# A change to a kernel

A Trainium2 kernel in Tile. Each change is traced through the code before it is run; then its result is given, and at the end why.

## The inputs

From the reference program:

~~~python
D_MODEL = 1024
BATCH = 1
SEQ = 256
DEPTH = 2
MEM_LEN = 256
HEAD_DIM = D_MODEL // 16
H_NA = 6
H_DIL = 6
H_MEM = 4
W_NA = H_NA * HEAD_DIM
W_DIL = H_DIL * HEAD_DIM
W_MEM = H_MEM * HEAD_DIM
MIX_WIDTH = W_NA + W_DIL + W_MEM
IN_WIDTH = 3 * W_NA + 3 * W_DIL + W_MEM
GRID_W = 64
NA_KH = 8
NA_KW = 16
NA_QROWS = 2
RPB_H = 2 * NA_KH - 1
RPB_W = 2 * NA_KW - 1
DIL_CFG = ((128, 1), (512, 4), (2048, 16))
DIL_QBLOCK = 128
ROPE_THETA = 10000.0
D_FF = 2816
N_EXPERTS = 8
TOP_K = 2
D_FF_EXPERT = 3584
MOE_BLOCK = 256
N_DENSE = (DEPTH + 1) // 2
N_MOE = DEPTH // 2
RMS_EPS = 1e-6
NEG_INF = -1e30
kernel_name = "hybrid_na_dilated_mem_moe_encoder"
_drawn_inputs = setup_inputs
def setup_inputs(seed: int = 0) -> dict:
    key = jax.random.key(seed)
    ks = jax.random.split(key, 24)
    f32 = jnp.float32
    def nrm(k, shape, scale):
        return jax.random.normal(k, shape, f32) * scale
    def gain(k, shape):
        return 1.0 + 0.05 * jax.random.normal(k, shape, f32)
    return {
        "x": nrm(ks[0], (BATCH, SEQ, D_MODEL), 1.0),
        "mem": nrm(ks[1], (BATCH, MEM_LEN, D_MODEL), 1.0),
        "g_attn": gain(ks[2], (DEPTH, D_MODEL)),
        "w_in": nrm(ks[3], (DEPTH, D_MODEL, IN_WIDTH), D_MODEL ** -0.5),
        "g_qk_na": gain(ks[4], (DEPTH, 2, HEAD_DIM)),
        "rpb_na": nrm(ks[5], (DEPTH, H_NA, RPB_H, RPB_W), 0.1),
        "g_qk_dil": gain(ks[6], (DEPTH, 2, HEAD_DIM)),
        "g_mem": gain(ks[7], (DEPTH, D_MODEL)),
        "w_mem_kv": nrm(ks[8], (DEPTH, D_MODEL, 2 * W_MEM), D_MODEL ** -0.5),
        "g_qk_mem": gain(ks[9], (DEPTH, 2, HEAD_DIM)),
        "g_out": gain(ks[10], (DEPTH, MIX_WIDTH)),
        "w_out": nrm(ks[11], (DEPTH, MIX_WIDTH, D_MODEL), MIX_WIDTH ** -0.5),
        "g_ffn": gain(ks[12], (DEPTH, D_MODEL)),
        "w_gate_dense": nrm(ks[13], (N_DENSE, D_MODEL, D_FF), D_MODEL ** -0.5),
        "w_up_dense": nrm(ks[14], (N_DENSE, D_MODEL, D_FF), D_MODEL ** -0.5),
        "w_down_dense": nrm(ks[15], (N_DENSE, D_FF, D_MODEL), D_FF ** -0.5),
        "w_router": nrm(ks[16], (N_MOE, D_MODEL, N_EXPERTS), D_MODEL ** -0.5),
        "w_gate_moe": nrm(ks[17], (N_MOE, N_EXPERTS, D_MODEL, D_FF_EXPERT), D_MODEL ** -0.5),
        "w_up_moe": nrm(ks[18], (N_MOE, N_EXPERTS, D_MODEL, D_FF_EXPERT), D_MODEL ** -0.5),
        "w_down_moe": nrm(ks[19], (N_MOE, N_EXPERTS, D_FF_EXPERT, D_MODEL), D_FF_EXPERT ** -0.5),
    }
def setup_inputs(seed=0):
    import zlib
    import numpy as np
    out = dict(_drawn_inputs(seed))
    spreads = {}
    factors = {}
    for name, (base, spread) in spreads.items():
        noise = np.random.default_rng([zlib.crc32(name.encode()), seed]).standard_normal(out[name].shape)
        drawn = base * np.exp(spread * noise) if base else spread * noise
        out[name] = __import__('jax').numpy.asarray(drawn.astype(out[name].dtype))
    for name, factor in factors.items():
        out[name] = (out[name] * factor).astype(out[name].dtype)
    return out
~~~

## The kernel

This version passes the check below. Parts that the changes do not touch are left out, as marked.

~~~python
import math
from contextlib import ExitStack
import concourse.bass as bass
import concourse.tile as tile
from concourse import mybir
from concourse._compat import with_exitstack
F32 = mybir.dt.float32
F32R = mybir.dt.float32r
BF16 = mybir.dt.bfloat16
I32 = mybir.dt.int32
AF = mybir.ActivationFunctionType
ALU = mybir.AluOpType
AX = mybir.AxisListType
D = 1024
T = 256
KT = D // 128
NT = T // 128
HD = 64
H_NA, H_DIL, H_MEM = 6, 6, 4
W_NA, W_DIL, W_MEM = H_NA * HD, H_DIL * HD, H_MEM * HD
GRID_W = 64
ROWS = T // GRID_W
NA_KH, NA_KW = 8, 16
RPB_H, RPB_W = 2 * NA_KH - 1, 2 * NA_KW - 1
DFF = 2816
NE = 8
DFE = 3584
EPS = 1e-6
CAP = 128
NEG = -1e30
C_ID, C_MADD, C_ROPE, C_LNC = 0, 128, 192, 448
C_IOTA = C_LNC + 2 * T
C_LT, C_NUM, C_ROWS, C_TRI, C_END = C_IOTA + 128, C_IOTA + 192, C_IOTA + 200, C_IOTA + 206, C_IOTA + 334
@with_exitstack
def encoder_kernel(ctx: ExitStack, tc: tile.TileContext, a: dict, consts: bass.AP, out: bass.AP):
    nc = tc.nc
    PSUM = bass.MemoryType.PSUM
    SPL, AHEAD = 3, 2
    const = ctx.enter_context(tc.tile_pool(name="const", bufs=1, reuse_waits="tile"))
    h = const.tile([128, NT, D], F32, name="h")
    cs = const.tile([128, 128], F32, name="cs")
    ones = const.tile([128, 1], F32, name="ones")
    gt = const.tile([128, 72], F32, name="gt")
    gq8 = const.tile([128, 8], F32, name="gq8")
# ... lines 45 to 47 left out
    G_ATTN, G_MEM, G_OUT, G_FFN, G_NA, G_QM = 0, 16, 32, 48, 64, 68
    groups = []
    raws = [const.tile([128, 2048], F32, name=f"raw{i}") for i in range(3)]
    his = [const.tile([128, 2048], F32R, name=f"whi{i}", tag=f"whi{i}") for i in range(SPL)]
    los = [const.tile([128, 2048], F32R, name=f"wlo{i}", tag=f"wlo{i}") for i in range(SPL)]
    slots, sent = [], [None]
    raw, spl, whole, free, once = {}, {}, list(raws), [], []
    pos_ = {"dma": 0, "split": 0, "use": 0, "end": 1 << 30, "most": 1 << 30}
    def wmat(ap, c0, n, kk=4):
        v = ap.rearrange("(k p) n -> p k n", p=128)
        return [v[:, i:i + kk, c0:c0 + n] for i in range(0, KT, kk)]
    def wrows(ap, k0, k1):
        v = ap.rearrange("(k p) n -> p k n", p=128)
        return [v[:, i:min(i + 2, k1), :] for i in range(k0, k1, 2)]
    def shaped(t, g):
        return t[:, :g.shape[1] * g.shape[2]].rearrange("p (a b) -> p a b", a=g.shape[1])
    def load(dst, src):
        with tc.issue_after(sent[0]) if sent and sent[0] else ExitStack():
            dma = nc.sync.dma_start(dst, src)
        if sent:
            sent[0] = dma.ins
    def halves(t):
        return [t[:, :1024], t[:, 1024:]]
# ... lines 71 to 84 left out
    def issue_split(engine=None):
# ... lines 86 to 88 left out
        slot = (his[i % SPL], los[i % SPL]) if i < n_dense else slots[(i - n_dense) % len(slots)]
        hi, lo = (shaped(x, g) for x in slot)
# ... lines 91 to 98 left out
        if any(t is x for x in once):
# ... lines 100 to 103 left out
        else:
            raw[i] = t
    def next_group(ahead=None):
        i = pos_["use"]
        if ahead is None:
            ahead = AHEAD if i < n_dense else len(slots) - 1
        while pos_["split"] < min(len(groups), i + 1 + ahead, pos_["most"]):
            issue_split()
        pos_["use"] += 1
        return spl.pop(i)
    def more_raw(tag):
        for i in range(2):
            whole.append(const.tile([128, 2048], F32, name=f"raw{tag}{i}", tag=f"{tag}{i}"))
        fill()
    def released(i):
        free.append(raw.pop(i))
        fill()
    O_DIL, O_MEM = 3 * W_NA, 3 * W_NA + 3 * W_DIL
# ... lines 122 to 124 left out
    for l in range(2):
# ... lines 126 to 129 left out
        for c0, n in proj_cols:
# ... lines 131 to 134 left out
        if l == 0:
            groups += wmat(a["w_mem_kv"][1], 0, W_MEM, 8)
            for c0, n in ffn_chunks:
                kk = 8 if n <= 256 else 4
                groups += wmat(a["w_gate_dense"][0], c0, n, kk) + wmat(a["w_up_dense"][0], c0, n, kk)
            groups += wrows(a["w_down_dense"][0], 0, DFF // 128)
    n_dense = len(groups)
    def expert_groups(e, chunks, pairs=False):
        wg, wu = ([v.rearrange("e (k p) n -> p (e k) n", p=128) for v in (a[nm][0, bass.ds(e, 1)],)][0]
                  for nm in ("w_gate_moe", "w_up_moe"))
        wd = a["w_down_moe"][0, bass.ds(e, 1)].rearrange("e (k p) n -> p (e k) n", p=128)
        res = []
        for i, c in enumerate(chunks):
            c0 = c * 512
            ks = range(0, KT, 2)
            order = [(w, k) for k in ks for w in (wg, wu)] if pairs else [(w, k) for w in (wg, wu) for k in ks]
            res += [w[:, k:k + 2, c0:c0 + 512] for w, k in order]
            for b in chunks[max(i - 1, 0):i] + (chunks[-1:] if c == chunks[-1] else []):
                res += [wd[:, k:k + 1, :] for k in range(4 * b, 4 * b + 4)]
        return res
    NCH = DFE // 512
    groups += expert_groups(0, list(range(NCH)))
    def mm3(ps, xs, ws, start, stop):
        (xh, xl), (wh, wl) = xs, ws
        nc.tensor.matmul(ps, xh, wh, start=start, stop=False)
        nc.tensor.matmul(ps, xh, wl, start=False, stop=False)
        return nc.tensor.matmul(ps, xl, wh, start=False, stop=stop).ins
    def rsqrt(pool, dst, src, scale, n):
        shape = [128] + (n if isinstance(n, list) else [n])
        xv, y, t = (pool.tile(shape, F32, name=f"rs_{v}{math.prod(shape)}", tag=f"rs_{v}", bufs=2) for v in "xyt")
        E = nc.vector
        E.tensor_scalar(xv, src, scale, EPS, op0=ALU.mult, op1=ALU.add)
        E.tensor_scalar(y.bitcast(I32), xv.bitcast(I32), -0.5, float(0x5F3759DF), op0=ALU.mult, op1=ALU.add)
        for i in range(3):
            E.tensor_tensor(t, y, y, op=ALU.mult)
            E.scalar_tensor_tensor(t, t, -0.5, xv, op0=ALU.mult, op1=ALU.mult)
            E.scalar_tensor_tensor(dst if i == 2 else y, t, 1.5, y, op0=ALU.add, op1=ALU.mult)
    def row_rstd(pool, dst, src):
        ss = pool.tile([128, NT, 2], F32, name="ss", bufs=2)
        for part in range(4):
            last = square(pool.tile([128, D // 2], F32, name="junk"), ss, src, part)
        rstd_of(pool, dst, ss)
        return last
    def square(junk, ss, src, part):
        q, t = divmod(part, NT)
        return nc.scalar.activation(junk, src[:, t, q * 512:q * 512 + 512], AF.Square, accum_out=ss[:, t, q:q + 1]).ins
    def rstd_of(pool, dst, ss):
        nc.vector.tensor_tensor(ss[:, :, 0], ss[:, :, 0], ss[:, :, 1], op=ALU.add)
        rsqrt(pool, dst, ss[:, :, 0], 1.0 / D, NT)
    def gcol(base, l, k):
        return gt[:, base + 8 * l + k:base + 8 * l + k + 1]
    def dense():
        st = ExitStack()
        with st:
            dp = st.enter_context(tc.tile_pool(name="dense", bufs=1))
            psum = st.enter_context(tc.tile_pool(name="densep", bufs=1, space=PSUM))
            cd = dp.tile([128, C_IOTA - C_MADD], F32, name="cd")
            mh1 = const.tile([128, KT, T], F32R, name="mh1", tag="m0")
            ml1 = const.tile([128, KT, T], F32R, name="ml1", tag="m1")
            vm = [dp.tile([128, NT, W_MEM], F32, name=f"vm{l}") for l in range(2)]
            kmT = [dp.tile([128, 2, T], F32, name=f"kmT{l}") for l in range(2)]
            rs_m = dp.tile([128, NT], F32, name="rs_m")
# ... lines 197 to 201 left out
            warm = dp.tile([128, 1], F32, name="warm")
            nc.scalar.activation(warm, ones, AF.Exp)
            def bank(tag, bufs):
                return psum.tile([128, 512], F32, name=tag, tag=tag, bufs=bufs)
            def acc():
                return bank("acc", 3)
            def sbank():
                return bank("s", 2)
            def tr():
                return bank("tr", 2)
            def transposed(src, dst_h, dst_l, gbase, l):
                for k in range(KT):
                    pt = (sbank if k % 2 else tr)()
                    for t in range(NT):
                        nc.tensor.transpose(pt[:, t * 128:(t + 1) * 128], src[:, t, k * 128:(k + 1) * 128], ident)
                    g = gcol(gbase, l, k)
                    last = nc.scalar.activation(dst_h[:, k, :], pt[:, :T], AF.Copy, scale=g)
                    nc.vector.scalar_tensor_tensor(dst_l[:, k, :], pt[:, :T], g, dst_h[:, k, :].bitcast(F32),
                                                   op0=ALU.mult, op1=ALU.subtract)
                return tc.issue_after(last.ins)
# ... lines 222 to 235 left out
            def head_norm(pool, src, n, between=None):
                v = src.rearrange("p t (h d) -> p t h d", d=HD)
                sq = pool.tile([128, NT, 6, HD], F32, name="hn_sq", tag="hn", bufs=2)[:, :, :n]
                ss = pool.tile([128, NT, 6], F32, name="hn_ss", bufs=2)[:, :, :n]
                rs = pool.tile([128, NT, 6], F32, name="hn_rs", bufs=2)[:, :, :n]
                nc.scalar.activation(sq, v, AF.Square)
                nc.vector.reduce_sum(ss, sq, axis=AX.X)
                rsqrt(pool, rs, ss, 1.0 / HD, [NT, n])
                if between:
                    between()
                nc.vector.tensor_tensor(v, v, rs[:, :, :, None].to_broadcast([128, NT, n, HD]), op=ALU.mult)
            def to_heads(dst, src, c0, scale):
                pt = tr()
                for t in range(NT):
                    nc.tensor.transpose(pt[:, t * 128:(t + 1) * 128], src[:, t, c0:c0 + 128], ident)
                if scale is None:
                    nc.scalar.activation(dst, pt[:, :T], AF.Copy)
                else:
                    nc.scalar.activation(dst, pt[:, :T], AF.Copy, scale=scale)
            def mem_keys(pool, l, xh, xl):
                km = pool.tile([128, NT, W_MEM], F32, name="km", tag="q_mem")
                def done(t, ps):
                    nc.scalar.activation(km[:, t, :], ps[:, :W_MEM], AF.Copy, scale=rs_m[:, t:t + 1])
                project(xh, xl, W_MEM, done)
                head_norm(pool, km, H_MEM)
                return km
            def mem_turn(l, km):
                for j in range(2):
                    to_heads(kmT[l][:, j, :], km, j * 128, gt[:, G_QM + 2 * l + 1:G_QM + 2 * l + 2])
            def mem_values(l, xh, xl):
                def done(t, ps):
                    nc.scalar.activation(vm[l][:, t, :], ps[:, :W_MEM], AF.Copy, scale=rs_m[:, t:t + 1])
                return project(xh, xl, W_MEM, done)
            def attention_layer(l):
                with ExitStack() as sa:
                    ap = sa.enter_context(tc.tile_pool(name=f"attn{l}", bufs=1, reuse_waits="tile"))
                    wk = ap
                    uh = const.tile([128, KT, T], F32R, name="uh", tag="u0")
                    ul = const.tile([128, KT, T], F32R, name="ul", tag="u1")
                    qk_dil = ap.tile([128, NT, 2 * W_DIL], F32, name="qk_dil")
                    qk_na = ap.tile([128, NT, 2 * W_NA], F32, name="qk_na")
                    v_dil = ap.tile([128, NT, W_DIL], F32, name="v_dil")
                    v_na = ap.tile([128, NT, W_NA], F32, name="v_na")
                    qTd = ap.tile([128, 3, T], F32, name="qTd")
                    kTd = ap.tile([128, 3, T], F32, name="kTd")
                    qmT = ap.tile([128, 2, T], F32, name="qmT")
                    rope = ap.tile([128, 2, NT, 2, HD], F32, name="rope")
                    gdil = ap.tile([128, 2, HD], F32, name="gdil")
                    rs_u = ap.tile([128, NT], F32, name="rs_u")
                    rs_o = ap.tile([128, 3, NT], F32, name="rs_o")
                    if l == 0:
                        mt = ap.tile([128, NT, D], F32, name="mt", tag="bias")
                        mh = ap.tile([128, KT, T], F32R, name="mh", tag="oh")
                        ml = ap.tile([128, KT, T], F32R, name="ml", tag="ol")
                        grow = ap.tile([72, 128], F32, name="grow", tag="sq", bufs=3)
# ... lines 291 to 312 left out
                    win = [ap.tile([128, H_NA // 2, span], F32, name=f"win{i}", tag=f"win{i}") for i in range(2)]
# ... lines 314 to 330 left out
                    bias = ap.tile([128, H_NA, 2 + ROWS, GRID_W], F32, name="bias", tag="bias")
# ... lines 332 to 341 left out
                    qT = ap.tile([128, 3, T], F32, name="qT", tag="win0")
                    kT = ap.tile([128, 3, T], F32, name="kT", tag="win1")
                    oh = ap.tile([128, KT, T], F32R, name="oh", tag="oh")
                    ol = ap.tile([128, KT, T], F32R, name="ol", tag="ol")
                    sqs = {}
                    def attend(grp, pr, qT, kT, v, biases):
                        po, pTs = bank("o", 1), []
                        for j in range(2):
# ... lines 350 to 354 left out
                            mn = wk.tile([128, NT], F32, name="mn", bufs=4)
                            ls = wk.tile([128, NT], F32, name="ls", bufs=4)
                            p = wk.tile([128, NT, T], F32, name="p", bufs=3)
# ... lines 358 to 380 left out
                            pT = wk.tile([128, NT, T], F32, name="pT", bufs=2)
# ... lines 382 to 389 left out
                        sq = wk.tile([128, T], F32, name="sq", tag="sq", bufs=3)
# ... lines 391 to 398 left out
                    def group_rstd(grp, width):
                        pss = bank("o", 1)
                        for t in range(NT):
                            nc.tensor.matmul(pss[:, t:t + 1], sqs[grp][:, t * 128:(t + 1) * 128], ones,
                                             start=True, stop=True)
                        rsqrt(wk, rs_o[:, grp, :], pss[:, :NT], 1.0 / width, NT)
                    def out_proj(grp, b0, banks):
                        banks, c0 = list(banks), 0
                        while c0 < D:
# ... lines 408 to 419 left out
                            c0 += n
                    def cols(dst, c0, n):
                        def done(t, ps):
                            nc.scalar.activation(dst[:, t, c0:c0 + n], ps[:, :n], AF.Copy, scale=rs_u[:, t:t + 1])
                        project(uh, ul, n, done)
                    def na_bias(hd):
                        return [bias[:, hd, 2 - 2 * t:2 - 2 * t + ROWS].rearrange("p a b -> p (a b)")
                                for t in range(NT)]
                    def dil_bias(hd):
                        return [lnc[:, t, :] for t in range(NT)]
                    for s in range(2):
                        cols(qk_dil, s * W_DIL, W_DIL)
                        x = qk_dil.rearrange("p t (s h d) -> p t s h d", s=2, d=HD)[:, :, s]
                        def turned():
                            t1 = wk.tile([128, NT, H_DIL, HD], F32, name="rp1", tag="hn", bufs=2)
                            rb = [rope[:, s, :, i, None, :].to_broadcast([128, NT, H_DIL, HD]) for i in range(2)]
                            nc.gpsimd.tensor_tensor(t1, x, rb[1], op=ALU.mult)
                            nc.vector.tensor_tensor(x, x, rb[0], op=ALU.mult)
                            hf = HD // 2
                            nc.vector.tensor_tensor(x[..., :hf], x[..., :hf], t1[..., hf:], op=ALU.add)
                            nc.vector.tensor_tensor(x[..., hf:], x[..., hf:], t1[..., :hf], op=ALU.add)
# ... lines 441 to 453 left out
                    q_mem = ap.tile([128, NT, W_MEM], F32, name="q_mem", tag="q_mem")
# ... lines 455 to 476 left out
            def dense_ffn():
                with ExitStack() as sf:
                    fp = sf.enter_context(tc.tile_pool(name="ffn", bufs=1, reuse_waits="tile"))
                    NF = DFF // 128
                    uh = const.tile([128, KT, T], F32R, name="uh", tag="u0")
                    ul = const.tile([128, KT, T], F32R, name="ul", tag="u1")
                    rs = fp.tile([128, NT], F32, name="rs")
# ... lines 484 to 486 left out
                    hTh = fp.tile([128, NF, T], F32R, name="hTh", tag="hTh")
                    hTl = fp.tile([128, NF, T], F32R, name="hTl", tag="hTl")
                    for c0, n in ffn_chunks:
# ... lines 490 to 492 left out
                        def keep(t, ps):
                            gu.append(ps)
                        project(uh, ul, n, keep)
                        sg = [fp.tile([128, 512], F32, name="sg", bufs=2)[:, :n] for _ in range(NT)]
# ... lines 497 to 500 left out
                        for t in range(NT):
                            hc = fp.tile([128, 512], F32, name="hc", bufs=2)[:, :n]
# ... lines 503 to 529 left out
    def moe():
        with ExitStack() as st:
            mp = st.enter_context(tc.tile_pool(name="moe", bufs=1, reuse_waits="tile"))
            psum = st.enter_context(tc.tile_pool(name="moep", bufs=1, space=PSUM, reuse_waits="tile"))
            for i in range(RAW_MOE):
                whole.append(mp.tile([128, 2048], F32, name=f"rawm{i}"))
# ... lines 536 to 540 left out
            slots.append(halves(const.tile([128, 2048], F32R, name="wlast", tag=f"whi{b}")))
            def tr():
                return psum.tile([128, 512], F32, name="tr", bufs=2)
            def cb():
                return psum.tile([128, 512], F32, name="cb", bufs=2)
            ss = mp.tile([128, NT, 2], F32, name="ss")
            rs = mp.tile([128, NT], F32, name="rs")
            cm = mp.tile([128, C_TRI - C_IOTA], F32, name="cm")
            load(cm, consts[:, C_IOTA:C_TRI])
            tri = mp.tile([128, 128], F32, name="tri", tag="th", bufs=2)
            load(tri, consts[:, C_TRI:])
            hg = mp.tile([128, NT, D], F32, name="hg")
            gf = a["g_ffn"][1]
            load(hg[:, 1, :], bass.AP(tensor=gf.tensor, offset=gf.offset, ap=[[0, 128], [1, D]]))
            wr = mp.tile([128, KT, 32], F32, name="wr", tag="sg", bufs=2)
            padded = nc.gpsimd.memset(wr, 0.0)
            load(wr[:, :, :NE], a["w_router"][0].rearrange("(k p) e -> p k e", p=128))
            acc = mp.tile([128, 2048], F32, name="once")
            free.append(mp.tile([128, 1024], F32, name="rawh"))
# ... lines 560 to 562 left out
            phTs = [mp.tile([128, T], F32R, name=f"phT{i}") for i in range(3)]
            yh = mp.tile([128, 2, 512], F32R, name="yh", tag="yh")
            yl = mp.tile([128, 2, 512], F32R, name="yl", tag="yl")
# ... lines 566 to 568 left out
            whole.append(const.tile([128, 2048], F32, name="rawlast", tag=f"wlo{b}"))
            fill()
            junk = mp.tile([128, 512], F32, name="junk", tag="th", bufs=2)
# ... lines 572 to 578 left out
            hTs = [mp.tile([128, 4, T], F32, name=f"hT{i}", tag=f"x2{i}") for i in range(2)]
            more = psum.tile([128, 2, 512], F32, name="y", bufs=1)
# ... lines 581 to 592 left out
            pl = psum.tile([128, 512], F32, name="gu", bufs=2)
# ... lines 594 to 596 left out
            lgT = mp.tile([128, T], F32, name="lgT", tag="ph")
            def busy(ins, n):
                idle = psum.tile([128, 2, 512], F32, name="y", bufs=1)
                with tc.issue_after(ins):
                    for _ in range(n):
                        nc.tensor.matmul(idle[:, 0, :T], hTs[0][:, 0, :128], hTs[0][:, 0, :], start=True, stop=True)
# ... lines 603 to 606 left out
            lg = mp.tile([128, NT, NE], F32, name="lg")
# ... lines 608 to 612 left out
            first = mp.tile([128, NT, NE], F32, name="first")
            rank0 = mp.tile([128, NT], F32, name="rank0")
            selb0 = mp.tile([128, NT], BF16, name="selb0")
# ... lines 616 to 619 left out
            trib = mp.tile([128, 128], BF16, name="trib", tag="sg", bufs=2)
            oneb = mp.tile([128, 128], BF16, name="oneb", tag="tl", bufs=2)
            nc.vector.tensor_copy(trib, tri)
            nc.vector.memset(oneb, 1.0)
            def places(sel, n):
                pp = tr()
                nc.tensor.matmul(pp[:, 0:n], trib, sel[0], start=True, stop=True)
                nc.tensor.matmul(pp[:, n:2 * n], trib, sel[1], start=True, stop=False)
                nc.tensor.matmul(pp[:, n:2 * n], oneb, sel[0], start=False, stop=True)
                nc.tensor.matmul(pp[:, 2 * n:3 * n], oneb, sel[0], start=True, stop=False)
                return pp, nc.tensor.matmul(pp[:, 2 * n:3 * n], oneb, sel[1], start=False, stop=True)
            pp, placed = places([selb0[:, t:t + 1] for t in range(NT)], 1)
            busy(placed.ins, 1)
            pos0 = mp.tile([128, NT], F32, name="pos0")
            nc.vector.tensor_tensor(pos0, rank0, pp[:, :NT], op=ALU.add)
            regs = mp.tile([128, 2 * NE], I32, name="regs")
            nc.vector.tensor_copy(regs[:, 0:1], pp[:, NT:NT + 1])
            xs = [[mp.tile([128, KT, CAP], F32R, name=f"x{i}{j}", tag=f"x{i}{j}") for j in range(2)] for i in range(3)]
            posS = mp.tile([128, NT, NE], F32, name="posS")
            gateS = mp.tile([128, NT, NE], F32, name="gateS")
            def one_hot(col, io, w=CAP):
                ph = mp.tile([128, NT, CAP], F32, name="ph", tag="ph")
                shape = [128, NT, CAP // w, w]
                nc.vector.tensor_tensor(ph.rearrange("p t (a b) -> p t a b", b=w),
                                        io[:, None, None, :w].to_broadcast(shape),
                                        (pos if col == 0 else posS)[:, :, col:col + 1, None].to_broadcast(shape),
                                        op=ALU.is_equal)
                return ph
            def turn_hot(ph, dst):
                pt = tr()
                for t in range(NT):
                    nc.tensor.transpose(pt[:, t * 128:(t + 1) * 128], ph[:, t, :], ident)
                nc.scalar.activation(dst, pt[:, :T], AF.Copy)
            def gather(col, first, slot, bank, between=None):
                io = cm[:, :128]
                if first:
                    io = mp.tile([128, 128], F32, name="io2", tag="eqm")
                    nc.vector.tensor_scalar(io, cm[:, :128], float(first), None, op0=ALU.add)
                at = pos0[:, :, None] if col == 0 else posS[:, :, col:col + 1]
                ph = mp.tile([128, NT, CAP], F32, name="ph", tag="ph")
                for t in range(NT):
                    last = nc.vector.tensor_scalar(ph[:, t, :], io, at[:, t], rs[:, t:t + 1], op0=ALU.is_equal,
                                                   op1=ALU.mult)
                xh, xl = xs[slot]
                for q in range(2):
                    px = bank().rearrange("p (k c) -> p k c", k=4)
                    for k in range(4):
                        kk = q * 4 + k
                        for t in range(NT):
                            nc.tensor.matmul(px[:, k, :], hg[:, t, kk * 128:(kk + 1) * 128], ph[:, t, :],
                                             start=t == 0, stop=t == NT - 1)
                    if between and q == 0:
                        got = between(last.ins)
                    d = xh[:, q * 4:q * 4 + 4, :]
                    nc.scalar.activation(d, px, AF.Copy)
                    nc.vector.tensor_tensor(xl[:, q * 4:q * 4 + 4, :], px, d.bitcast(F32), op=ALU.subtract)
                if slot == 2 or col == 1:
                    turn_hot(one_hot(col, io), phTs[slot])
                return got if between else None
            m1 = mp.tile([128, NT], F32, name="m1")
            gtm = mp.tile([128, NT, NE, NE], F32, name="gtm")
            eqm = mp.tile([128, NT, NE, NE], F32, name="eqm")
            rank = mp.tile([128, NT, NE], F32, name="rank")
            sel = mp.tile([128, NT, NE], F32, name="sel")
            selb = mp.tile([128, NT, NE], BF16, name="selb")
# ... lines 685 to 687 left out
            def choices(ins):
                with tc.issue_after(ins):
                    nc.vector.tensor_tensor(gtm, lj, li, op=ALU.is_gt)
                    nc.vector.tensor_tensor(eqm, lj, li, op=ALU.is_equal)
                    nc.vector.tensor_tensor(eqm, eqm, lt[:, None].to_broadcast([128, NT, NE, NE]), op=ALU.mult)
                    nc.vector.tensor_tensor(gtm, gtm, eqm, op=ALU.add)
                    nc.vector.reduce_sum(rank, gtm, axis=AX.X)
                    nc.vector.tensor_scalar(selb, rank, 1.5, None, op0=ALU.is_lt)
                    nc.vector.tensor_scalar(sel, rank, 1.5, None, op0=ALU.is_lt)
                    nc.vector.reduce_max(m1, lg, axis=AX.X)
                return places([selb[:, t, :] for t in range(NT)], NE)[0]
            pp = gather(0, 0, 0, cb, choices)
            pos = mp.tile([128, NT, NE], F32, name="pos")
            nc.vector.scalar_tensor_tensor(pos.rearrange("p t e -> p (t e)"), sel.rearrange("p t e -> p (t e)"),
                                           -1024.0, pp[:, :2 * NE], op0=ALU.mult, op1=ALU.add)
            cnt = mp.tile([128, NE], F32, name="cnt")
            nc.vector.tensor_copy(cnt, pp[:, 2 * NE:3 * NE])
            gate = mp.tile([128, NT, NE], F32, name="gate")
            gs = mp.tile([128, NT], F32, name="gs")
# ... lines 707 to 714 left out
            nc.vector.tensor_tensor(gate, gate, gs[:, :, None].to_broadcast([128, NT, NE]), op=ALU.mult)
            def take(y):
                for q in range(2):
                    nc.scalar.activation(yh[:, q, :], y[q], AF.Copy)
                for q in range(2):
                    nc.vector.tensor_tensor(yl[:, q, :], y[q], yh[:, q, :].bitcast(F32), op=ALU.subtract)
            def combine(col, slot, bank):
                for q in range(2):
                    for t in range(NT):
                        pc = bank()
                        ts = slice(t * 128, t * 128 + 128)
                        pq = phTs[slot][:, ts]
                        nc.tensor.matmul(pc, pq, yh[:, q, :], start=True, stop=False)
                        nc.tensor.matmul(pc, pq, yl[:, q, :], start=False, stop=True)
                        hv = h[:, t, q * 512:q * 512 + 512]
                        nc.vector.scalar_tensor_tensor(hv, pc, gateS[:, t, col:col + 1], hv, op0=ALU.mult, op1=ALU.add)
            yacc = [once[i].rearrange("p (q n) -> p q n", q=2) for i in range(2)]
            def segment(seg, mode, before, after):
                pos_["end"] = pos_["use"] + 12 * len(seg[2])
                if isinstance(mode, int):
                    small_segment(seg, mode, before, after)
                else:
                    for i in range(pos_["use"], pos_["split"]):
                        if i in raw:
                            released(i)
                    split_segment(seg, mode, before, after)
                while pos_["split"] < min(len(groups), pos_["end"] + len(slots) - 1):
                    issue_split()
                assert pos_["use"] == pos_["end"]
            def small_segment(seg, w, before, after):
# ... lines 745 to 747 left out
                xr = mp.tile([128, KT, 64], F32, name="xr", tag="tl", bufs=2)[:, :, :w]
                for q in range(2):
                    ks = slice(q * 4, q * 4 + 4)
                    nc.gpsimd.tensor_tensor(xr[:, ks, :], xs[slot][0][:, ks, :w].bitcast(F32),
                                            xs[slot][1][:, ks, :w].bitcast(F32), op=ALU.add)
                y = psum.tile([128, 2, 512], F32, name="y", bufs=1)[:, 0, :n]
                for i in range(pos_["use"], pos_["split"]):
                    spl.pop(i)
                def take_raw(many):
                    i = pos_["use"]
                    pos_["use"] += many
                    return list(range(i, i + many)), [shaped(raw[j], groups[j]) for j in range(i, i + many)]
                def gate_up():
                    ps = psum.tile([128, 512], F32, name="gu", bufs=2)[:, :n]
                    for ks in ([0, 1], [2, 3], [4, 5], [6, 7]) if paired[col] else ([0, 1, 2, 3, 4, 5, 6, 7],):
                        taken, v = take_raw(len(ks))
                        half = len(ks) // 2
                        for k in ks:
                            for j in range(ng):
                                m, c0 = j * n // 512, j * n % 512
                                nc.tensor.matmul(ps[j * w:j * w + w, :], xr[:, k, :],
                                                 v[m * half + (k - ks[0]) // 2][:, k % 2, c0:c0 + n],
                                                 start=k == 0, stop=k == KT - 1)
                            if k % 2 and len(ks) == KT:
                                released(taken.pop(0))
                        for i in taken:
                            released(i)
                    t = mp.tile([128, 512], F32, name="sg", bufs=2)[:, :n]
                    nc.scalar.copy(t, ps)
                    return t
                def turn(t):
                    nf = n // 128
                    pt = tr().rearrange("p (f c) -> p f c", f=4)[:, :nf, :]
                    for f in range(nf):
                        nc.tensor.transpose(pt[:, f, :], t[:, f * 128:(f + 1) * 128], ident)
                    s = mp.tile([128, 4, 64], F32, name="hs", tag="th", bufs=2)[:, :nf, :]
                    nc.scalar.activation(s, pt[:, :, :64], AF.Silu)
                    nc.vector.tensor_tensor(s, pt[:, :, 64:], s, op=ALU.mult)
                    return [s[:, f % nf, f // nf * w:f // nf * w + w] for f in range(4)]
                def down(s, first, last):
                    for f in range(4):
                        taken, v = take_raw(1)
                        for j in range(ng):
                            nc.tensor.matmul(y[j * w:j * w + w, :], s[f], v[0][:, 0, j * n:j * n + n],
                                             start=first and f == 0, stop=last and f == 3)
                        released(taken[0])
                s = None
                for c in chunks:
                    t = gate_up()
                    for col_, slot_, v in before[chunks.index(c):][:1]:
                        if v:
                            take(v)
                        combine(col_, slot_, cb)
                    if c == 0:
                        turn_hot(one_hot(col, cm[:, :128], w), phTs[slot])
                    if s is not None:
                        down(s, c == chunks[1], False)
                    s = turn(t)
                    if c == chunks[-1]:
                        for g in after:
                            gather(*g, cb)
                        pos_["split"] = pos_["end"]
                down(s, len(chunks) == 1, True)
                rows = [cm[:, 198 + ng + j:199 + ng + j] for j in range(ng)]
                hi, lo = ([v.rearrange("p q c -> p (q c)")[:, j * n:j * n + n] for j in range(ng)] for v in (yh, yl))
                for j in range(ng):
                    nc.scalar.activation(hi[j], y, AF.Copy, scale=rows[j])
                for j in range(ng):
                    nc.vector.scalar_tensor_tensor(lo[j], y, rows[j], hi[j].bitcast(F32), op0=ALU.mult,
                                                   op1=ALU.subtract)
            def split_segment(seg, mode, before, after):
                col, slot, chunks, final = seg
                tiles = [slot, 2] if mode == "two" else [slot]
                bank = tr if mode == "two" else cb
                if mode == "two" and col != 1:
                    gather(col, CAP, 2, bank)
                y0 = psum.tile([128, 2, 512], F32, name="y", bufs=1)
                y = [[y0[:, q, :] for q in range(2)]]
                if mode == "two":
                    y.append([cb() for _ in range(2)])
                def turn(hc):
                    pt = tr().rearrange("p (f c) -> p f c", f=4)
                    for f in range(4):
                        nc.tensor.transpose(pt[:, f, :], hc[:, f * 128:(f + 1) * 128], ident)
                    th = mp.tile([128, 4, 128], F32R, name="th", bufs=2)
                    tl = mp.tile([128, 4, 128], F32R, name="tl", bufs=2)
                    nc.scalar.activation(th, pt, AF.Copy)
                    nc.vector.tensor_tensor(tl, pt, th.bitcast(F32), op=ALU.subtract)
                    return th, tl
                def gate_up():
                    hcs = [mp.tile([128, 512], F32, name="sg", bufs=2) for _ in tiles]
                    ps = {}
                    def part(m, kg, i, w):
                        if i == 0 and kg == 0:
                            ps[m] = [psum.tile([128, 512], F32, name="gu", bufs=2) for _ in tiles]
                        x = xs[tiles[i]]
                        for k in range(2):
                            kk = kg * 2 + k
                            mm3(ps[m][i], (x[0][:, kk, :], x[1][:, kk, :]), (w[0][:, k, :], w[1][:, k, :]),
                                kk == 0, kk == KT - 1)
                        if kg == 3 and m == 0:
                            nc.scalar.activation(hcs[i], ps[m][i], AF.Silu)
                        elif kg == 3:
                            nc.vector.tensor_tensor(hcs[i], ps[m][i], hcs[i], op=ALU.mult)
                    if mode == "two":
                        for kg in range(4):
                            w = next_group()
                            for i in range(2):
                                part(0, kg, i, w)
                        ws = [next_group(len(slots) - 1 - kg) for kg in range(4)]
                        for i in range(2):
                            for kg in range(4):
                                part(1, kg, i, ws[kg])
                            if len(chunks) == 1:
                                hcs[i] = turn(hcs[i])
                    else:
                        for gi in range(8):
                            m, kg = (gi % 2, gi // 2) if paired[col] else (gi // 4, gi % 4)
                            part(m, kg, 0, next_group())
                    return hcs
                def down(ths, first, last):
                    for f in range(4):
                        wh, wl = next_group()
                        for i, (th, tl) in enumerate(ths):
                            for q in range(2):
                                sl = slice(q * 512, q * 512 + 512)
                                mm3(y[i][q], (th[:, f, :], tl[:, f, :]), (wh[:, 0, sl], wl[:, 0, sl]),
                                    first and f == 0, last and f == 3)
                ths = None
                for c in chunks:
                    hcs = gate_up()
                    for col_, slot_, v in before[chunks.index(c):][:1]:
                        if v:
                            take(v)
                        combine(col_, slot_, bank)
                    if c == 0 and col != 1:
                        turn_hot(one_hot(col, cm[:, :128]), phTs[slot])
                    if ths is not None:
                        down(ths, c == chunks[1], False)
                    ths = hcs if mode == "two" and len(chunks) == 1 else [turn(hc) for hc in hcs]
                    if c == chunks[-1]:
                        for g in after:
                            gather(*g, bank)
                down(ths, len(chunks) == 1, True)
                for i in reversed(range(len(tiles))):
                    v = y[i]
                    if col == 1:
                        for q in range(2):
                            if chunks[0] == 0:
# ... lines 897 to 913 left out
            rk = mp.tile([128, NE], F32, name="rk")
            perm = mp.tile([128, NE, NE], F32, name="perm", tag="sg", bufs=2)
            srt = mp.tile([128, NT, NE, NE], F32, name="srt", tag="gtm")
            tie = mp.tile([128, NE, NE], F32, name="tie", tag="eqm")
# ... lines 918 to 939 left out
            plan = [((0, 0, every, True), [(2, 0, 1)]),
# ... lines 941 to 953 left out
                    ((3, 1, every, True), [(4, 0, 1)]),
                    ((1, 0, [6], True), []),
                    ((4, 1, every, True), [])]
            for seg, _ in plan[1:]:
                groups.extend(expert_groups(ids[seg[0] - 1], seg[2], paired[seg[0]]))
            before = []
            def states():
                return [dict(raw), dict(spl), list(free), dict(pos_)]
            sent.clear()
            for seg, after in plan:
                saved, left = states(), []
                def arm(mode):
                    for d, v in zip((raw, spl, free, pos_), saved):
                        d.clear()
                        d.extend(v) if isinstance(d, list) else d.update(v)
                    segment(seg, mode, before if seg[3] else [], after)
                    left.append([[(k, id(v)) for k, v in sorted(raw.items())], sorted(spl), [id(v) for v in free],
                                 dict(pos_)])
# ... lines 972 to 974 left out
                def choose(modes):
                    if len(modes) == 1:
                        return arm(modes[0][0])
                    with tc.If(n > modes[0][1]) as br:
                        arm(modes[0][0])
                    with br.Else():
                        choose(modes[1:])
                choose(modes)
                assert all(x == left[0] for x in left), left
                if seg[3]:
                    before = [(*seg[:2], None)] + ([(1, 2, [yacc[1][:, q, :] for q in range(2)])] if col == 1 else [])
            combine(*before[0][:2], cb)
            ov = out.rearrange("b (t p) d -> p (b t) d", p=128)
            for q in range(2):
                for t in range(NT):
                    sl = slice(q * 512, q * 512 + 512)
                    nc.sync.dma_start(ov[:, t, sl], h[:, t, sl])
    RAW_MOE = 3
# ... lines 993 to 995 left out
_INS = ["x", "mem", "g_attn", "w_in", "g_qk_na", "rpb_na", "g_qk_dil", "g_mem", "w_mem_kv", "g_qk_mem",
# ... lines 997 to 1007 left out
    col = p % GRID_W
# ... lines 1009 to 1028 left out
def kernel(**inputs):
# ... lines 1030 to 1036 left out
    for name in _INS:
# ... lines 1038 to 1040 left out
        args[name] = nc.dram_tensor(f"in_{name}_dram", x.shape, _mybir.dt.from_np(x.dtype), kind="ExternalInput").ap()
    cat = [_np.asarray(inputs[nm]).reshape(16, 128) for nm in ("g_attn", "g_mem", "g_out", "g_ffn")]
    for nm in ("g_qk_na", "g_qk_mem"):
        cat.append(_np.tile(_np.asarray(inputs[nm]).reshape(4, HD), (1, 2)))
    arrays["gains_dram"] = _np.ascontiguousarray(_np.concatenate(cat))
    args["gains"] = nc.dram_tensor("gains_dram", (72, 128), F32, kind="ExternalInput").ap()
    arrays["consts_dram"] = _constants()
    consts = nc.dram_tensor("consts_dram", (128, C_END), F32, kind="ExternalInput").ap()
    out = nc.dram_tensor("out_dram", (1, T, D), F32, kind="ExternalOutput").ap()
# ... lines 1050 to 1054 left out
~~~

## The check

Each version is built for the chip and then run in the instruction-level simulator with its race detector on. The run must end, and the outputs must be finite and agree with the reference within bounds. A version can fail by a data race, a semaphore race, a deadlock, NaN or inf, wrong values, a read of memory that it has not written, or a refusal by the build. The simulator fills memory that was never written with NaN and refuses most reads of bytes that still belong to an earlier tile. Tile gives a tile its slot at its first write; tiles of one tag take their slots in the order in which the code first writes them, while other ready work may be reordered; a deadlock over slots is found when the kernel is built.

## Change 1, to the kernel above

~~~diff
--- before.py
+++ after.py
@@ -139,7 +139,7 @@
                 groups += wmat(a["w_gate_dense"][0], c0, n, kk) + wmat(a["w_up_dense"][0], c0, n, kk)
             groups += wrows(a["w_down_dense"][0], 0, DFF // 128)
     n_dense = len(groups)
-    def expert_groups(e, chunks, pairs=False):
+    def expert_groups(e, chunks, pairs=False, by_columns=False):
         wg, wu = ([v.rearrange("e (k p) n -> p (e k) n", p=128) for v in (a[nm][0, bass.ds(e, 1)],)][0]
                   for nm in ("w_gate_moe", "w_up_moe"))
         wd = a["w_down_moe"][0, bass.ds(e, 1)].rearrange("e (k p) n -> p (e k) n", p=128)
@@ -148,9 +148,13 @@
             c0 = c * 512
             ks = range(0, KT, 2)
             order = [(w, k) for k in ks for w in (wg, wu)] if pairs else [(w, k) for w in (wg, wu) for k in ks]
-            res += [w[:, k:k + 2, c0:c0 + 512] for w, k in order]
-            for b in chunks[max(i - 1, 0):i] + (chunks[-1:] if c == chunks[-1] else []):
-                res += [wd[:, k:k + 1, :] for k in range(4 * b, 4 * b + 4)]
+            both = [w[:, k:k + 2, c0:c0 + 512] for w, k in order]
+            before, this = ([wd[:, k:k + 1, :] for k in range(4 * b, 4 * b + 4)] for b in (c - 1, c))
+            last = c == chunks[-1]
+            if by_columns and last:
+                this = [wd[:, 4 * c:4 * c + 4, k:k + 256] for k in range(0, D, 256)]
+                both, before = before, both
+            res += both + (before if i else []) + (this if last else [])
         return res
     NCH = DFE // 512
     groups += expert_groups(0, list(range(NCH)))
@@ -728,6 +732,32 @@
                         nc.tensor.matmul(pc, pq, yl[:, q, :], start=False, stop=True)
                         hv = h[:, t, q * 512:q * 512 + 512]
                         nc.vector.scalar_tensor_tensor(hv, pc, gateS[:, t, col:col + 1], hv, op0=ALU.mult, op1=ALU.add)
+            ov = out.rearrange("b (t p) d -> p (b t) d", p=128)
+            ends = []
+            def finish(c, y, row):
+                x = xs[c // 2 * 2][c % 2].rearrange("p k c -> p (k c)")
+                hi, lo = x[:, :256], x[:, 256:512]
+                if row is None:
+                    nc.scalar.activation(hi, y, AF.Copy)
+                    nc.vector.tensor_tensor(lo, y, hi.bitcast(F32), op=ALU.subtract)
+                else:
+                    nc.scalar.activation(hi, y, AF.Copy, scale=row)
+                    nc.vector.scalar_tensor_tensor(lo, y, row, hi.bitcast(F32), op0=ALU.mult, op1=ALU.subtract)
+                ends.append((c, hi, lo))
+                if c:
+                    store(*ends.pop(0))
+                if c == 3:
+                    store(*ends.pop(0))
+            def store(c, hi, lo):
+                col, slot = plan[-1][0][:2]
+                pc = cb()
+                for t in range(NT):
+                    pq, pv = phTs[slot][:, t * 128:t * 128 + 128], pc[:, t * 256:t * 256 + 256]
+                    nc.tensor.matmul(pv, pq, hi, start=True, stop=False)
+                    nc.tensor.matmul(pv, pq, lo, start=False, stop=True)
+                    hv = h[:, t, c * 256:c * 256 + 256]
+                    nc.vector.scalar_tensor_tensor(hv, pv, gateS[:, t, col:col + 1], hv, op0=ALU.mult, op1=ALU.add)
+                    nc.sync.dma_start(ov[:, t, c * 256:c * 256 + 256], hv)
             yacc = [once[i].rearrange("p (q n) -> p q n", q=2) for i in range(2)]
             def segment(seg, mode, before, after):
                 pos_["end"] = pos_["use"] + 12 * len(seg[2])
@@ -750,6 +780,8 @@
                     ks = slice(q * 4, q * 4 + 4)
                     nc.gpsimd.tensor_tensor(xr[:, ks, :], xs[slot][0][:, ks, :w].bitcast(F32),
                                             xs[slot][1][:, ks, :w].bitcast(F32), op=ALU.add)
+                last_of_all = seg is plan[-1][0]
+                rows = [cm[:, 198 + ng + j:199 + ng + j] for j in range(ng)]
                 y = psum.tile([128, 2, 512], F32, name="y", bufs=1)[:, 0, :n]
                 for i in range(pos_["use"], pos_["split"]):
                     spl.pop(i)
@@ -784,6 +816,23 @@
                     nc.scalar.activation(s, pt[:, :, :64], AF.Silu)
                     nc.vector.tensor_tensor(s, pt[:, :, 64:], s, op=ALU.mult)
                     return [s[:, f % nf, f // nf * w:f // nf * w + w] for f in range(4)]
+                def down_columns(s):
+                    z = psum.tile([128, 512], F32, name="gu", bufs=2)
+                    for c in range(4):
+                        taken, v = take_raw(1)
+                        j, c0 = c * 256 // n, c * 256 % n
+                        for f in range(4):
+                            nc.tensor.matmul(z[j * w:j * w + w, c0:c0 + 256], s[f], v[0][:, f, :],
+                                             start=f == 0, stop=f == 3)
+                        released(taken[0])
+                        finish(c, z[:, c0:c0 + 256], rows[j])
+                def take_parts():
+                    hi, lo = ([v.rearrange("p q c -> p (q c)")[:, j * n:j * n + n] for j in range(ng)] for v in (yh, yl))
+                    for j in range(ng):
+                        nc.scalar.activation(hi[j], y, AF.Copy, scale=rows[j])
+                    for j in range(ng):
+                        nc.vector.scalar_tensor_tensor(lo[j], y, rows[j], hi[j].bitcast(F32), op0=ALU.mult,
+                                                       op1=ALU.subtract)
                 def down(s, first, last):
                     for f in range(4):
                         taken, v = take_raw(1)
@@ -793,6 +842,9 @@
                         released(taken[0])
                 s = None
                 for c in chunks:
+                    if last_of_all and c == chunks[-1]:
+                        down(s, c == chunks[1], True)
+                        take_parts()
                     t = gate_up()
                     for col_, slot_, v in before[chunks.index(c):][:1]:
                         if v:
@@ -800,23 +852,22 @@
                         combine(col_, slot_, cb)
                     if c == 0:
                         turn_hot(one_hot(col, cm[:, :128], w), phTs[slot])
-                    if s is not None:
+                    if last_of_all and c == chunks[-1]:
+                        combine(col, slot, cb)
+                    elif s is not None:
                         down(s, c == chunks[1], False)
                     s = turn(t)
                     if c == chunks[-1]:
                         for g in after:
                             gather(*g, cb)
                         pos_["split"] = pos_["end"]
+                if last_of_all:
+                    return down_columns(s)
                 down(s, len(chunks) == 1, True)
-                rows = [cm[:, 198 + ng + j:199 + ng + j] for j in range(ng)]
-                hi, lo = ([v.rearrange("p q c -> p (q c)")[:, j * n:j * n + n] for j in range(ng)] for v in (yh, yl))
-                for j in range(ng):
-                    nc.scalar.activation(hi[j], y, AF.Copy, scale=rows[j])
-                for j in range(ng):
-                    nc.vector.scalar_tensor_tensor(lo[j], y, rows[j], hi[j].bitcast(F32), op0=ALU.mult,
-                                                   op1=ALU.subtract)
+                take_parts()
             def split_segment(seg, mode, before, after):
                 col, slot, chunks, final = seg
+                last_of_all = seg is plan[-1][0]
                 tiles = [slot, 2] if mode == "two" else [slot]
                 bank = tr if mode == "two" else cb
                 if mode == "two" and col != 1:
@@ -875,6 +926,9 @@
                                     first and f == 0, last and f == 3)
                 ths = None
                 for c in chunks:
+                    if last_of_all and c == chunks[-1]:
+                        down(ths, c == chunks[1], True)
+                        take(y[0])
                     hcs = gate_up()
                     for col_, slot_, v in before[chunks.index(c):][:1]:
                         if v:
@@ -882,12 +936,25 @@
                         combine(col_, slot_, bank)
                     if c == 0 and col != 1:
                         turn_hot(one_hot(col, cm[:, :128]), phTs[slot])
-                    if ths is not None:
+                    if last_of_all and c == chunks[-1]:
+                        combine(col, slot, bank)
+                    elif ths is not None:
                         down(ths, c == chunks[1], False)
                     ths = hcs if mode == "two" and len(chunks) == 1 else [turn(hc) for hc in hcs]
                     if c == chunks[-1]:
                         for g in after:
                             gather(*g, bank)
+                if last_of_all:
+                    for c in range(4):
+                        wh, wl = next_group()
+                        if c % 2 == 0:
+                            z = psum.tile([128, 512], F32, name="gu", bufs=2)
+                        zc = z[:, c % 2 * 256:c % 2 * 256 + 256]
+                        (th, tl), = ths
+                        for f in range(4):
+                            mm3(zc, (th[:, f, :], tl[:, f, :]), (wh[:, f, :], wl[:, f, :]), f == 0, f == 3)
+                        finish(c, zc, None)
+                    return
                 down(ths, len(chunks) == 1, True)
                 for i in reversed(range(len(tiles))):
                     v = y[i]
@@ -955,7 +1022,7 @@
                     ((1, 0, [6], True), []),
                     ((4, 1, every, True), [])]
             for seg, _ in plan[1:]:
-                groups.extend(expert_groups(ids[seg[0] - 1], seg[2], paired[seg[0]]))
+                groups.extend(expert_groups(ids[seg[0] - 1], seg[2], paired[seg[0]], seg is plan[-1][0]))
             before = []
             def states():
                 return [dict(raw), dict(spl), list(free), dict(pos_)]
@@ -983,12 +1050,6 @@
                 assert all(x == left[0] for x in left), left
                 if seg[3]:
                     before = [(*seg[:2], None)] + ([(1, 2, [yacc[1][:, q, :] for q in range(2)])] if col == 1 else [])
-            combine(*before[0][:2], cb)
-            ov = out.rearrange("b (t p) d -> p (b t) d", p=128)
-            for q in range(2):
-                for t in range(NT):
-                    sl = slice(q * 512, q * 512 + 512)
-                    nc.sync.dma_start(ov[:, t, sl], h[:, t, sl])
     RAW_MOE = 3
     pos_["most"] = n_dense
     dense()
~~~

### Trace

1. The diff, hunk by hunk.
- `expert_groups`: new flag `by_columns`; in the last chunk the down weights become four `[128, 4, 256]` column blocks, and `both` and `before` swap.
- New `finish` and `store`: write `hi`/`lo` into `xs[0]` and `xs[2]`, matmul into `cb()`, update `h`, DMA to `ov`.
- `small_segment`: `rows` moves up; new `down_columns` with one `gu` PSUM tile `z`; `take_parts` factored out; chunk 6 reordered.
- `split_segment`: the same reordering, and a column tail with two `gu` tiles.
- The flag is passed for `plan[-1]`, which is `(4, 1, every, True)`.
- The final `combine` and the four output DMAs go.

2. Group order. For any other segment, with consecutive chunks, `before if i else []` equals the old `chunks[i-1:i]`; for `[6]`, i = 0 gives `both + this`, as before. For the last segment, chunk 6 yields down rows of chunk 5 (4 groups), gate/up (8), column blocks (4). Total 8 + 5·12 + 16 = 84 = `12 * len(seg[2])`. The consumers take `down`, `gate_up`, then the columns, which matches. A column block is 4·256 = 1024 elements, the size of `wd[:, k:k + 1, :]`, so it fits a half slot. `fill` and `issue_split` are partly left out.

3. Accumulation in `y`. Chunk 1 starts the group (`c == chunks[1]`); at chunk 6 `down(s, False, True)` closes it with chunk 5. `take_parts` or `take(y[0])` writes `yh`/`yl`. Is the earlier segment's content of `yh` consumed by then? `before` has at most two entries, used at chunks 0 and 1, so yes. `combine(col, slot, ...)` adds chunks 0 to 5 into `h`; the tail adds chunk 6. `phTs[1]` is written at `c == 0`. The sum is complete.

4. Slots in `finish`. `xs[c // 2 * 2][c % 2]` gives `xs[0][0]`, `xs[0][1]`, `xs[2][0]`, `xs[2][1]`. The segment itself uses slot 1, so its operands stay intact. Each tile is written before `store` reads it, in F32R by the same engine pair as in `take`. `xs[0]` last served segment `(1, 0, [6])`, which is over. Tag `x2{i}` is shared with `hTs`; `busy(placed.ins, 1)` reads `hTs[0]` before the gathers, and `xs[2]` is already written later by `gather`, so the slot can pass. `ends` runs: c=0 append; c=1 store 0; c=2 store 1; c=3 store 2 and 3. It is empty for the next arm.

5. `store`. `pc` is one bank; t=0 writes columns 0:256, t=1 columns 256:512 with `start=True`. The second start clears bits and leaves data, and group 0 is already closed. The VectorE read and TensorE write share a bank in one tile, which Tile serialises. One PSUM input per VectorE instruction. Each DMA reads `hv` after its update; eight DMAs cover 2 × 4 × 256 columns.

6. Split tail. `z` is new for c=0 and c=2; `mm3` writes all 128 partitions of 256 columns with `start` at f=0; `finish(c, zc, None)` reads exactly those. `(th, tl), = ths` needs one tile, so mode "two" would raise at build; the mode list is left out. The printed lines give nothing against this arm.

7. Small tail, geometry. The lines defining `ng` and `n` are left out, but `down` fixes ng·n = 1024 and the transposes need ng·w = 128. `turn` uses `f // nf * w` within 64 columns, and `rows` spans six constant columns (`C_ROWS` to `C_TRI`, 200 to 206): w=64, ng=2, n=512 uses 200–201; w=32, ng=4, n=256 uses 202–205. Both agree with the constants.

8. Small tail, w=64. c=0: j=0, c0=0. The matmuls write `z[0:64, 0:256]`. `finish(0, z[:, 0:256], rows[0])` then runs `nc.scalar.activation(hi, y, AF.Copy, scale=row)` over all 128 partitions. Who wrote `z[64:128, 0:256]` under this tile? Nobody: `z` is a fresh `psum.tile(..., name="gu", bufs=2)`, and those partitions are first written at c=2 (j=1, c0=0). c=1 repeats this on columns 256:512. Only c=2 and c=3 read fully written regions. In `take_parts`, by contrast, `down` has written every j of `y` before the read.

9. Small tail, w=32. c0 = 0 always, j = c. c=0 writes `z[0:32, 0:256]` and reads 128 partitions; 32:128 are unwritten. c=1 leaves 64:128, c=2 leaves 96:128; only c=3 is whole. The `gu` slots rotate through every `gate_up`, so these bytes hold an earlier `ps` tile's finite results. The zero in `rows[j]` would mask them numerically, but the simulator refuses most reads of bytes that still belong to an earlier tile; the refusal comes at the read, before any scaling.

10. Is the small arm executed? `choose(modes)` picks an arm on the token count, and the lines building `modes` are left out. From the inputs: 256 tokens, top 2, 8 experts give 512 assignments, mean 64. Expert 0 runs first; the others go through `ids` and the sorting tiles `rk`, `perm`, `srt`, `tie`. Column 1 carries the two-tile handling (`col == 1`, `yacc`), which points to descending order by count. Column 4 is then the fourth largest of seven, near the median, about 64. A count of at most 64 takes a small arm; above it the split arm, where step 6 found nothing. The placement of columns 5 to 7 in the plan is left out; ending on column 4 suggests an order chosen by hand and does not settle the arm. Either side of 64 is plausible.

11. Remaining places. `rows` uses `ng`, defined in the left-out lines above it. PSUM gains no tag: `gu`, `cb` and `y` exist; `z` is live alone after the last `ps` is copied to `t`, so two `gu` slots suffice, and in the split tail the first `z` is released after `finish(1, ...)`. The removed tail held only the final `combine` and DMAs, both replaced inside every arm. `plan` is bound before `store` is called.

12. Weighing. One fault stands on printed lines: `finish(c, z[:, c0:c0 + 256], rows[j])` reads partitions of `z` that this tile has not written, at c=0, on every schedule once the small arm runs. It depends on the data only through the arm chosen. If the split arm runs, the riskiest access is the reuse of `xs[2]` in `finish`, closed by its write preceding `store`, and the version should pass. With the count of the last segment near 64 and a small arm written for exactly such experts, the forecast leans to the refused read of stale PSUM bytes.

Verdict before the run: it reads memory that it has not written, or goes out of bounds (chance of passing: 40 in 100).

### Result

The version read memory that it had not written, or went out of bounds.

~~~text
RuntimeError: Attempt to read data for psum tensor gu_23370 (id: 1058) accessed memory that's potentially conflicting with
  - gu_23227 (line 793, id: 1050)
~~~

## Trying a fix

Step 8 (with step 9 for w=32) found this: `gu_23370` is likely `z` of `down_columns`, and `gu_23227`, made at line 793, likely an earlier `ps` of `gate_up`. The repair must give all of `z` finite contents before the first `finish`, because `rows[j]` masks only afterwards.

~~~diff
--- before.py
+++ after.py
@@ -819,4 +819,5 @@
                 def down_columns(s):
                     z = psum.tile([128, 512], F32, name="gu", bufs=2)
+                    nc.vector.memset(z, 0.0)
                     for c in range(4):
                         taken, v = take_raw(1)
~~~

The memset makes every byte of `z` belong to this tile, and each `start=True` matmul overwrites its own block; clearing written-bits leaves the other zeros readable. `rows[j]` then masks finite values at both widths. No tile is added, and the memset is the first write in the same `gu` order. What remains is whatever the first fault hid: the reuse of `xs[0]` and `xs[2]`, or the output DMAs inside the arms. Both look sound on the printed lines. Chance of passing: 83 in 100.

The patched version passed the check.

The pass confirms that defined contents for `z` close the refused read, and nothing later in the run failed; no chip ran the patched version. The patch removes the read of another tile's bytes and keeps the whole change; as the mask follows the read, the sums likely do not depend on the patch. It gives up a little freedom: the first column matmul waits for the memset. "must give all of `z` finite contents" is too strong: reading and contracting only the written `w` partitions could also do. The markers and the hunk headers put line 793 at the `ps` of `gate_up` in `small_segment`, and the only line that the patch adds acts on `z` of `down_columns`, so `gu_23370` is that `z`.

## Why change 1 failed

The deciding rule comes from the check: most reads of bytes that still belong to an earlier tile are refused, and for the read here no factor the value is multiplied by afterwards changes that. Before the change, the same masked read was safe because `down` wrote every `j` of `y` before it.

The Trainium skill, PSUM — Partial Sum Buffer, says that bytes a matmul does not write keep their old data and stay readable. The stale values are likely finite `ps` results which `rows[j]` likely zeroes (`_constants` is left out), so on a chip the failing version would likely give the same sums; that was not run.

The trace in hindsight. Step 8 decided it, asking who wrote `z[64:128, 0:256]` under the fresh tile; step 9 set the refusal ahead of the mask, and both hold. Step 7 inferred `ng` and `n` from their uses, the defining lines being left out. Step 10 guessed the arm from left-out `modes` and `ids`; the result indicates that a small arm ran for the last segment, but does not say whether `w` was 64 or 32. The split tail of step 6 was then not run for this segment. The pass of the patched version showed no second fault on the path that ran, which agrees with steps 4 and 5 there.

To carry over. When a change writes a fresh tile in parts and reads it between them, compare the partitions and columns of each read with those written so far under that tile. A zero mask applied after the read does not make the read of an earlier tile's bytes pass the simulator.
